# A change to a kernel

A Trainium2 kernel in raw Bass. Each change is traced through the code before it is run; then its result is given, and at the end why.

## The inputs

From the reference program:

~~~python
D_MODEL = 2048
BATCH = 1
SEQ = 512
DEPTH = 1
D_CONV = D_MODEL // 2
CONV_WIDTH = 31
D_POOL = D_MODEL // 2
POOL_WINDOWS = (2, 4, 8, 16)
N_POOL_GROUPS = len(POOL_WINDOWS)
POOL_GROUP_DIM = D_POOL // N_POOL_GROUPS
N_BRANCHES = 2
D_IN_PROJ = 2 * D_CONV + D_POOL + N_BRANCHES * D_MODEL
D_FF = 5632
FFN_CONV_WIDTH = 3
PLE_DIM = 256
EPS = 1e-6
kernel_name = "hybrid_conformer_pool_gated_block"
_drawn_inputs = setup_inputs
def setup_inputs(seed: int = 0) -> dict:
    key = jax.random.key(seed)
    ks = jax.random.split(key, 32)
    nrm = lambda k, shape, scale: jax.random.normal(k, shape, jnp.float32) * scale
    gain = lambda k, n: 1.0 + 0.01 * jax.random.normal(k, (n,), jnp.float32)
    return {
        "x": nrm(ks[0], (BATCH, SEQ, D_MODEL), 1.0),
        "p": nrm(ks[1], (DEPTH, BATCH, SEQ, PLE_DIM), 1.0),
        "mix_pre_g": gain(ks[2], D_MODEL),
        "w_in": nrm(ks[3], (D_MODEL, D_IN_PROJ), D_MODEL ** -0.5),
        "conv_a_w": nrm(ks[4], (CONV_WIDTH, D_CONV), CONV_WIDTH ** -0.5),
        "conv_a_b": nrm(ks[5], (D_CONV,), 0.01),
        "ln_a_g": gain(ks[6], D_CONV),
        "ln_a_b": nrm(ks[7], (D_CONV,), 0.01),
        "w_a_out": nrm(ks[8], (D_CONV, D_MODEL), D_CONV ** -0.5),
        "pool_w": nrm(ks[9], (N_POOL_GROUPS, POOL_GROUP_DIM, POOL_GROUP_DIM), POOL_GROUP_DIM ** -0.5),
        "pool_scale": 1.0 + 0.1 * jax.random.normal(ks[10], (D_POOL,), jnp.float32),
        "w_b_out": nrm(ks[11], (D_POOL, D_MODEL), D_POOL ** -0.5),
        "w_o": nrm(ks[12], (D_MODEL, D_MODEL), D_MODEL ** -0.5),
        "mix_post_g": gain(ks[13], D_MODEL),
        "ffn_pre_g": gain(ks[14], D_MODEL),
        "w_up": nrm(ks[15], (D_MODEL, 2 * D_FF), D_MODEL ** -0.5),
        "conv_f_w": nrm(ks[16], (FFN_CONV_WIDTH, 2 * D_FF), FFN_CONV_WIDTH ** -0.5),
        "conv_f_b": nrm(ks[17], (2 * D_FF,), 0.01),
        "w_down": nrm(ks[18], (D_FF, D_MODEL), D_FF ** -0.5),
        "ffn_post_g": gain(ks[19], D_MODEL),
        "w_ple": nrm(ks[20], (PLE_DIM, D_MODEL), PLE_DIM ** -0.5),
        "w_ple_gate": nrm(ks[21], (D_MODEL, D_MODEL), D_MODEL ** -0.5),
        "ple_post_g": gain(ks[22], D_MODEL),
    }
def setup_inputs(seed=0):
    import zlib
    import numpy as np
    out = dict(_drawn_inputs(seed))
    spreads = {}
    factors = {'mix_pre_g': 6.708,
     'conv_a_b': 23.226,
     'ln_a_g': 46.657,
     'ln_a_b': 49.544,
     'mix_post_g': 30.668,
     'ffn_pre_g': 36.441,
     'conv_f_b': 37.076,
     'ffn_post_g': 173.955,
     'ple_post_g': 200.0}
    for name, (base, spread) in spreads.items():
        noise = np.random.default_rng([zlib.crc32(name.encode()), seed]).standard_normal(out[name].shape)
        drawn = base * np.exp(spread * noise) if base else spread * noise
        out[name] = __import__('jax').numpy.asarray(drawn.astype(out[name].dtype))
    for name, factor in factors.items():
        out[name] = (out[name] * factor).astype(out[name].dtype)
    return out
~~~

## The kernel

This version passes the check below. Parts that the changes do not touch are left out, as marked.

~~~python
from contextlib import ExitStack
import numpy as np
import concourse.bass as bass
from concourse import mybir
F32 = mybir.dt.float32
F32R = mybir.dt.float32r
ALU = mybir.AluOpType
ACT = mybir.ActivationFunctionType
AX = mybir.AxisListType
P = 128
TOK = 512
BLK = TOK // P
D = 2048
DC = D // P
W = 512
NG = D // W
H = D // 2
# ... lines 18 to 27 left out
PLEC = PLE // P
# ... lines 29 to 40 left out
U_S = U_F + 4 * GRP
# ... lines 42 to 46 left out
PASSES = (4, 4, 3)
N_DOWN = PRODUCTS * NS
QUADS = FC // 4
N_PLE = N_DOWN + 2 * PRODUCTS * QUADS
ORDER = (W11, T3, T1, T2, W22, W21, T4)
def pair_units(p, h):
    quads = PASSES[p]
    if p + h == 0:
        units = [(W11, q) for q in range(quads)]
        units += [(mat, q) for q in range(quads) for mat in (T3, T1, T2)]
    else:
        units = [(mat, q) for q in range(quads) for mat in (W11, T3, T1, T2)]
    units += [(W22, q) for q in range(quads)]
    return units + [(mat, q) for q in ((3, 0, 1, 2) if quads == 4 else range(quads)) for mat in (W21, T4)]
DOWN = [(p, h, mat, q) for p in range(len(PASSES)) for h in range(2) for mat, q in pair_units(p, h)]
START = lambda p, h=0: 2 * PRODUCTS * sum(PASSES[:p]) + h * PRODUCTS * PASSES[p]
def bounds(p, h, mat):
    at = [k for k, (m, _) in enumerate(pair_units(p, h)) if m == mat]
    return at[0], at[-1]
U_D = U_S + N_DOWN
U_L = U_S + N_PLE
U_G = U_L + 4
# ... lines 69 to 79 left out
Q_O, Q_F, Q_E = HC, HC + DC, HC + 2 * DC
# ... lines 81 to 111 left out
class At:
    def __init__(self, c, i=None, k=0):
        self.c, self.i, self.k = c, i, k
    def __add__(self, n):
        return At(self.c + n, self.i, self.k)
    def value(self):
        return self.c if self.i is None or self.k == 0 else self.i * self.k + self.c
    def slot(self, n):
        assert self.k % n == 0
        return self.c % n
    def raw_count(self):
        assert self.k % RAW == 0
        return At(16 * (self.c // RAW + 1), self.i, 16 * self.k // RAW)
class Tally:
    def __init__(self, eng, sem):
        self.eng, self.sem, self.at = eng, sem, At(0)
    def __call__(self, ins):
        ins.then_inc(self.sem, 1)
        self.at = self.at + 1
    def settle(self, but=0):
        self.eng.wait_ge(self.sem, (self.at + -but).value())
    def enter(self, i, per, start=0):
        self.base = self.at.c - start * per
        self.at = At(self.base, i, per)
    def leave(self, n, per, start=0):
        assert self.at.c - self.base == per, f"the loop adds {self.at.c - self.base}, not {per}"
        self.at = At(self.base + n * per)
def build(nc, x, x_t, columns, p_t, w_in, w_a_out, pool_w, w_b_out, w_o, mix_post_g, w_up, w_down, ffn_post_g, w_ple,
# ... lines 140 to 143 left out
    rows_of = lambda a: a.rearrange("a (b t) (n f) -> t n (a b) f", t=P, f=W)
    ctx = ExitStack()
    with ctx:
        sem = lambda name: ctx.enter_context(nc.semaphore(name))
# ... lines 148 to 163 left out
        x3 = place("x3", [P, NG, BLK, W], F32, r4)
# ... lines 165 to 202 left out
        e_buf = [place(f"e_buf{n}", [P, BLK, W], F32, at) for n, at in
                 enumerate((r1 + FULL // 2, r1 + 3 * FULL // 4, r1 + FULL // 4, r5))]
        xt_raw = place("xt_raw", [P, DC, TOK], F32, r3)
        squares_out = place("squares_out", [P, NG, W], F32, r5 + D * 4)
# ... lines 207 to 218 left out
        p_hi = place("p_hi", [P, PLEC, TOK], F32R, r1)
        p_raw = place("p_raw", [P, PLEC, TOK], F32, r1 + 4096)
        p_lo = place("p_lo", [P, PLEC, TOK], F32R, r1 + 4096)
# ... lines 222 to 243 left out
        row_sum = small("row_sum", [P, BLK])
# ... lines 245 to 250 left out
        ps = ctx.enter_context(nc.psum_tensor("ps", [P, 8, TOK], F32))
# ... lines 252 to 267 left out
        blocks_done = sem("blocks_done")
        tiles_taken, dve_chain = sem("tiles_taken"), sem("dve_chain")
# ... lines 270 to 274 left out
        row_squares, row_sums_ready, x2_ready, x3_ready = (sem(n) for n in ("row_squares", "row_sums_ready", "x2_ready", "x3_ready"))
# ... lines 276 to 279 left out
        centred, squares_ready, squares_added = sem("centred"), sem("squares_ready"), sem("squares_added")
# ... lines 281 to 284 left out
        ple_taken, y_ready = sem("ple_taken"), sem("y_ready")
# ... lines 286 to 288 left out
        p_in, p_hi_ready, p_ready = sem("p_in"), sem("p_hi_ready"), sem("p_ready")
        out_done = sem("out_done")
# ... lines 291 to 298 left out
        def spread_pieces(p, mat):
            return p == len(PASSES) - 1 and mat in (T1, T2)
# ... lines 301 to 328 left out
        def _(sp):
# ... lines 330 to 332 left out
            def load(u, src, width):
                if not (u.i is None and u.c < RAW):
                    sp.wait_ge(lo_ready, (u + (1 - RAW)).value())
                    sp.sem_inc(slots_freed, 1)
                s = u.slot(RAW)
                sp.dma_start(w_raw[:, s].rearrange("p (k n) -> p k n", n=width), src).then_inc(raw_in[s], 16)
# ... lines 339 to 347 left out
            def turned_x(k):
                sp.dma_start(xt_raw[:, 2 * k:2 * k + 2], x_t[:, 2 * k:2 * k + 2]).then_inc(xt_in[k], 16)
# ... lines 350 to 356 left out
            with sp.Fori(1, HC) as c:
                win_units(At(U_A, c, 4), c + HC)
                win_units(At(U_A + 2, c, 4), c)
            with sp.Fori(0, HC) as c:
# ... lines 361 to 364 left out
                load(At(U_M1 + n), pw[:, 4 * n:4 * n + 4, :], PGD)
            half_column(At(U_M1 + 2), wb, 0, 0)
            win_units(At(U_M1 + 3), 3 * HC + DC + 1)
            half_column(At(U_M1 + 5), wb, P, 0)
            for first, start, w, gates in ((U_M1, 1, wb, 3 * HC + DC), (U_M2, 0, wa, 3 * HC)):
                with sp.Fori(start, DC // 2) as m2:
                    for j in range(2):
                        win_units(At(first + 3 * j, m2, 6), m2 * 2 + (gates + j))
                        half_column(At(first + 3 * j + 2, m2, 6), w, m2 * (2 * P) + j * P, 0)
            with sp.Fori(0, NG) as n:
                for v in range(DC // 2):
                    rows(At(U_O + v, n, 8), wo, 2 * v, n)
            def up_unit(u, col, h):
                load(u, w_up[bass.ds(col, 1), h].rearrange("c p (k n) -> (c p) k n", n=P), P)
            for h in range(2):
                for j in range(2):
                    up_unit(At(U_F + 2 * h + j), j * FC, h)
            for c in range(1, GRP):
                for j in range(2):
                    for h in range(2):
                        up_unit(At(U_F + 4 * c + 2 * j + h), j * FC + c, h)
            def ring_free(n):
                if n < 4:
                    sp.wait_ge(squares_ready, Q_O + DC)
                    if n == 3:
                        sp.wait_ge(spread_done, 4)
                elif n < 6:
                    sp.wait_ge(lo_ready, U_S)
                elif n < RING:
                    sp.wait_ge(units_done, U_S + n - RING + 1)
                else:
                    sp.wait_ge(units_done, U_S + PREVIOUS[n] + 1)
            def load_unit(n, src):
                ring_free(n)
                sp.dma_start(ring_raw[SLOT[n]][:], src).then_inc(ring_in[SLOT[n]], 16)
            def load_rows(n, w, k, col):
                ring_free(n)
                sp.dma_start(ring_raw[SLOT[n]].rearrange("p (k n) -> p k n", n=W),
                             w[:, k:k + 2, col * W:(col + 1) * W]).then_inc(ring_in[SLOT[n]], 16)
            for g in range(NS):
                n, gate, val = PRODUCTS * g, GRP + g, FC + GRP + g
                load_unit(n + W11, w_up[gate, 0])
                load_unit(n + W22, w_up[val, 1])
                load_unit(n + T1, w_up[val, 0])
                load_unit(n + T3, w_up[val, 0])
                load_unit(n + W21, w_up[gate, 1])
            for i, (p, h, mat, q) in enumerate(DOWN):
                quad = sum(PASSES[:p]) + q
                if mat in (W11, W21) or mat == T2 and p + h == 0:
                    load_unit(N_DOWN + i, w_down[quad, 1 if mat == W21 else 0, 2 * h])
                elif mat in (W22, T3):
                    load_unit(N_DOWN + i, w_down[quad, 1, 2 * h + 1])
                elif mat == T1:
                    load_unit(N_DOWN + i, w_down[quad, 0, 2 * h + 1])
            for n in range(NG):
                load_rows(U_L - U_S + n, wpl, 0, n)
# ... lines 421 to 430 stand in the diff
            nc.gpsimd.memset(ident[:], 0.0).then_inc(ident_zero, 1)
            pool.wait_ge(ident_zero, 1)
            nc.gpsimd.affine_select(out=ident[:], in_=ident[:], compare_op=ALU.not_equal, fill=1.0, base=0,
                                    pattern=[[-1, P]], channel_multiplier=1).then_inc(consts_ready, 1)
            nc.gpsimd.memset(ones[:], 1.0).then_inc(consts_ready, 1)
            nc.gpsimd.memset(eps[:], EPS).then_inc(consts_ready, 1)
            for t in range(PPAD):
                nc.gpsimd.memset(inv_count[:, t:t + 1], 1.0 / (t + 1)).then_inc(consts_ready, 1)
            pool.wait_ge(a_ready, HC)
            pool.dma_start(gain_o[:], on_all(mix_post_g)).then_inc(gain_o_in, 16)
            pool.wait_ge(x2_ready, NG * BLK)
            pool.dma_start(x2_dram, x2[:]).then_inc(x2_out, 16)
            def add_unit(n, src):
                pool.wait_ge(ring_in[SLOT[n]], landed(n))
                pool.dma_start(ring_raw[SLOT[n]][:], src, accum_op=ALU.add).then_inc(ring_added[SLOT[n]], 16)
            def store_block(quad, mat):
                pool.dma_start(gx_dram[quad, mat].rearrange("p (k t) -> p k t", k=2), g_blocks(quad)[mat]).then_inc(gx_out[quad % 2], 16)
            def store_products(c):
                quad = c // 4
                if c % 4 == 1:
                    pool.wait_ge(ff_ready, c + 1)
                    store_block(quad, W11)
                if c % 4 == 3:
                    pool.wait_ge(ff_ready, c + 1)
                    store_block(quad, W21)
                    store_block(quad, T4)
                    for k, mat in enumerate((T1, T3, T2, W22)):
                        pool.wait_ge(gsum_ready, 4 * quad + k + 1)
                        store_block(quad, mat)
            for c in range(GRP):
                if c == GRP - 2:
                    add_unit(T1, w_up[GRP, 0])
                    add_unit(T3, w_up[FC + GRP, 1])
                store_products(c)
            for g in range(NS):
                n = PRODUCTS * (g + 1)
                if g < NS - 1:
                    add_unit(n + T1, w_up[GRP + g + 1, 0])
                    add_unit(n + T3, w_up[FC + GRP + g + 1, 1])
                if g > 0:
                    store_products(GRP + g - 1)
            def load_blocks(p, mat):
                first, quads = sum(PASSES[:p]), PASSES[p]
                if spread_pieces(p, mat):
                    for q in range(quads):
                        pool.dma_start(piece(p, mat, q, raw=True)[:, 1], gx_dram[first + q, mat]).then_inc(xd_in[mat], 16)
                else:
                    pool.dma_start(xd_raw[mat][:, 0:quads, 1], gx_dram[first:first + quads, mat].rearrange("q p f -> p q f")).then_inc(xd_in[mat], 16)
            def add_down(i):
                if i < len(DOWN) and adds(N_DOWN + i):
                    p, h, mat, q = DOWN[i]
                    add_unit(N_DOWN + i, w_down[sum(PASSES[:p]) + q, 0, 2 * h + 1])
            def store_part(p, h, k):
                pair, buffer = 2 * p + h, (0, 2, 1, 3)[k]
                pool.wait_ge(d_taken, PRODUCTS * pair + (6, 5, 7, 4)[k])
                to = part_dram[h, k].rearrange("p (a f) -> p a f", a=2)
# ... lines 487 to 505 left out
            for i, (p, h, mat, q) in enumerate(DOWN):
                pair, quads = 2 * p + h, PASSES[p]
# ... lines 508 to 519 left out
                if h == 1 and nxt < len(PASSES):
# ... lines 521 to 532 left out
                    if at == 7 * quads - 4:
# ... lines 534 to 539 left out
                if p < len(PASSES) - 1:
# ... lines 541 to 544 left out
                    if at == 7 * quads - 1:
# ... lines 546 to 555 left out
                if i >= START(2, 1) + 12 and i < START(2, 1) + 14 or i > START(2, 1) + 14 and i <= START(2, 1) + 16:
                    n = i - START(2, 1) - 12 - (1 if i > START(2, 1) + 14 else 0)
                    pool.dma_start(x3[:, n], x2_dram[:, n]).then_inc(x2_in[n], 16)
                if i == START(2, 1) + 14:
                    pool.dma_start(p_raw[:], p_t.rearrange("(k q) t -> q k t", q=P)).then_inc(p_in, 16)
# ... lines 561 to 564 left out
        def _(pe):
# ... lines 566 to 579 left out
            def tile(u, t, hi, lo, chunks=DC, arrives=None, bank=None, banks=4, between=None):
                bank_free(t, banks)
                for k in range(chunks):
# ... lines 583 to 588 left out
                    chunk_products(ps[:, t.slot(4) if bank is None else bank], u + k // 8, k, hi, lo, chunks)
            def turn(src, base, c, bank0):
# ... lines 591 to 593 left out
                for b in range(BLK):
                    mm = pe.transpose(ps[:, bank0 + q, b * P:(b + 1) * P], src[:, n, b, q * P:(q + 1) * P], ident[:])
                mm.then_inc(turned, 1)
            def first_products(u, base, k, tile_bank):
                pe.wait_ge(turned_split, base + k + 1)
                for j in range(2):
                    if k % 8 == 0:
                        pe.wait_ge(lo_ready, u + 2 * (k // 8) + j + 1)
                    chunk_products(ps[:, tile_bank + j], At(u + 2 * (k // 8) + j), k, xg_hi, xg_lo, DC)
# ... lines 603 to 613 left out
            def rows(u, t, bank0, x_hi, x_lo, chunks, wait=None, ahead=None, by_block=0):
# ... lines 615 to 617 left out
                for v, b in order:
# ... lines 619 to 626 left out
                    for kk in range(2):
                        k, o = 2 * v + kk, ps[:, bank0 + b]
# ... lines 629 to 637 left out
            def spread(n, bank):
                pe.wait_ge(diag_ready, n - 1)
                for b in range(BLK):
                    mm = pe.matmul(ps[:, bank, b * P:(b + 1) * P], ones[:], diag[:, b], start=True, stop=True)
# ... lines 642 to 646 left out
            pe.matmul(ps[:, 7], ones[:], acc[:], start=True, stop=True).then_inc(spread_done, 1)
# ... lines 648 to 655 left out
            for c in range(HC):
# ... lines 657 to 664 left out
                for k in range(2):
                    at = (2 * (g % 2) + k) * PGD + mo * P
                    last = products(ps[:, MAP_BANKS[c]], u.slot(SLOTS), slice(at, at + P),
# ... lines 668 to 681 left out
            def mean():
                pe.wait_ge(mean_sum_ready, 1)
                pe.matmul(ps[:, 7], ones[:], acc[:], start=True, stop=True).then_inc(spread_done, 1)
            def variance():
                pe.wait_ge(squares_added, HC)
                for b in range(BLK):
                    mm = pe.matmul(ps[:, 4, b:b + 1], acc[:, b * P:(b + 1) * P], ones[:, 0:1], start=True, stop=True)
# ... lines 689 to 701 left out
            def up(u, t, first=False):
                for w in range(2 if first else 0, 2 * GRP):
                    if first and w == 2 * GRP - 1:
                        pe.wait_ge(tiles_taken, T_F + 1)
                    tile(u + 2 * w, t + w, xg_hi, xg_lo, bank=w, banks=8,
                         between=(lambda: spread(3, 7)) if first and w == 2 else None)
            up(At(U_F), At(T_F), first=True)
# ... lines 709 to 717 left out
            def product(g, idx):
# ... lines 719 to 729 left out
                o, s, w_low = ps[:, idx, 0:TOKH], (U_S + n) % SLOTS, ring_lo[SLOT[n]]
# ... lines 731 to 752 left out
            def down(i):
# ... lines 754 to 756 left out
                first, final = i - START(p, h) == ends[0], i - START(p, h) == ends[1]
                if first:
# ... lines 759 to 768 left out
                for k in range(2):
                    cols = slice(k * W, (k + 1) * W)
                    for b in range(2):
                        o, tok = ps[:, 2 * (g % 4) + b], slice(k * TOKH + b * P, k * TOKH + (b + 1) * P)
                        pe.matmul(o, x_tile[:, 0, tok], w_hi[:, s, cols], start=first and k == 0, stop=False)
# ... lines 774 to 778 left out
            pe.wait_ge(p_ready, 1)
            for n in range(NG):
# ... lines 781 to 784 left out
                else:
                    pe.wait_ge(ple_taken, 4 * (n - 1))
                rows(At(U_L + n), None, 4 * ((n + 1) % 2), p_hi, p_lo, PLEC, by_block=1)
            def turns(v):
                n = {0: 0, 1: 1, 3: 2, 5: 3}.get(v)
                if n is not None:
                    pe.wait_ge(x3_ready, BLK * (n + 1))
                    for c in range(4 * n, 4 * n + 4):
                        if c < 4:
                            pe.wait_ge(ple_taken, 4 * (NG - 2) + c + 1)
                        turn(x3, 2 * DC, c, 4)
            for n in range(NG):
                if n == 0:
                    pe.wait_ge(ple_taken, 4 * NG)
# ... lines 799 to 804 left out
        def _(act):
            f = act.activation
            def split(u):
# ... lines 808 to 811 left out
                f(w_hi[:, u.slot(SLOTS)], w_raw[:, u.slot(RAW)], ACT.Copy).then_inc(hi_ready, 1)
            def split_ring(n):
# ... lines 814 to 819 left out
                f(w_hi[:, (U_S + n) % SLOTS], raw_of(n), ACT.Copy).then_inc(hi_ready, 1)
            def step(u, ahead=True):
                act.wait_ge(units_done, (u + 1).value())
                if ahead:
                    split(u + SLOTS)
            def standard_deviation(total, src, blocks=slice(0, BLK)):
                f(std[:, blocks], src, ACT.Sqrt, bias=eps[:], scale=1.0 / total).then_inc(std_ready, 1)
            def row_squares_of(src, done):
                for b in range(BLK):
                    if done + b > 0:
                        act.wait_ge(row_squares, done + b)
                    f(squares_out[:], src[:, :, b], ACT.Square, accum_out=row_sum[:, b:b + 1]).then_inc(row_squares, 1)
                act.wait_ge(row_squares, done + BLK)
            def turned_high(base, c, bank0, dst, scale):
                act.wait_ge(turned, base - DC + c + 1)
                f(dst[:, c], ps[:, bank0 + c % 4], ACT.Identity, scale=scale).then_inc(turned_hi, 1)
            def block_done(b, before, end):
                if b < BLK - 1:
                    act.wait_ge(blocks_done, before + b + 1)
                else:
                    act.wait_ge(units_done, end)
            def load_table(function):
                f(unused[:], eps[:], function).then_inc(table_loaded, 1)
            def tile_squares(src, b, n, k):
                act.wait_ge(squares_ready, k)
                f(sq[:, 0] if k < Q_F else sq_t[:], src, ACT.Square, accum_out=sums[:, b, n:n + 1]).then_inc(squares_ready, 1)
# ... lines 846 to 871 left out
            f(tmp[:], ps[:, 7], ACT.Sqrt, bias=eps[:], scale=1.0 / D).then_inc(std_ready, 1)
# ... lines 873 to 886 left out
            for c in range(HC):
# ... lines 888 to 890 left out
                f(pooled_hi[:, c], pool_f[:], ACT.Copy).then_inc(pooled_hi_ready, 1)
# ... lines 892 to 903 left out
            for n in range(2):
                act.wait_ge(units_done, U_M1 + n + 1)
                for c in range(4 * n, 4 * n + 4):
                    f(mixed_hi[:, c], ps[:, MAP_BANKS[c]], ACT.Identity,
# ... lines 908 to 920 left out
            def layer_norm_factors():
                act.wait_ge(sums_done, 1)
                standard_deviation(H, ps[:, 4, 0:BLK])
# ... lines 924 to 936 left out
            def conv_branch_high():
                for c in range(HC):
                    act.wait_ge(silu_ready, c + 1)
                    f(a_hi[:, c], a_conv[:, c, PAD:], ACT.Copy).then_inc(a_hi_ready, 1)
            def merged_high(chunks):
                for c in chunks:
                    act.wait_ge(merged_ready, c + 1)
                    f(xg_hi[:, c], merged[:, c], ACT.Copy).then_inc(merged_hi_ready, 1)
# ... lines 945 to 955 left out
            for n in range(NG):
                act.dma_start(x2[:, n], rows_of(x)[:, n]).then_inc(x_back, 16)
            for n in range(NG):
# ... lines 959 to 963 left out
                for b in range(BLK):
                    if by_block:
                        block_done(b, 0, U_O + 8 * NG)
                    tile_squares(ps[:, 4 * ((n + 1) % 2) + b], b, n, Q_O + 4 * n + b)
                    if by_block and b >= BLK - 2:
                        act.wait_ge(row_sums_ready, b - 1)
                        blocks = slice(0, b + 1) if b == BLK - 2 else slice(b, BLK)
                        standard_deviation(D, row_sum[:, blocks], blocks)
# ... lines 972 to 979 left out
            standard_deviation(D, row_sum[:])
# ... lines 981 to 991 left out
            def high_sum(dst, src, k):
                act.wait_ge(s_ready, k + 1)
                f(dst[:], src[:], ACT.Copy).then_inc(s_hi_ready, 1)
# ... lines 995 to 1019 left out
            def block_high(p, mat):
                quads = PASSES[p]
                if spread_pieces(p, mat):
                    act.wait_ge(xd_in[mat], 16 * (p + quads))
                    for q in range(quads):
                        ins = f(piece(p, mat, q)[:, 0], piece(p, mat, q, raw=True)[:, 1], ACT.Copy)
                else:
                    act.wait_ge(xd_in[mat], 16 * (p + 1))
                    ins = f(xd[mat][:, 0:quads, 0], xd_raw[mat][:, 0:quads, 1], ACT.Copy)
# ... lines 1029 to 1033 left out
                act.wait_ge(gate_scaled, c - GRP + 1)
                first_tap(gate_c, up_gate, c, 0)
            for g in range(NS):
                n, before = PRODUCTS * g, GRP + g - 1
                if g > 0:
                    step_ring(n - 1)
                    val_tap(before)
                    step_ring(n)
                    gate_tap(before)
                else:
                    step_ring(n)
                step_ring(n + 1)
                if g > 0:
                    act.wait_ge(c_taken, PRODUCTS * g)
                else:
                    act.wait_ge(gx_out[0], g_stored(0))
                f(p1[:], ps[:, W11, 0:TOKH], ACT.Copy).then_inc(p1_ready, 1)
                step_ring(n + 2)
                if g > 0:
                    gelu(before)
                step_ring(n + 3)
                step_ring(n + 4)
                step_ring(n + 5)
            act.wait_ge(xd_in[W11], 16)
            f(xd[W11][:, 0:2, 0], xd_raw[W11][:, 0:2, 1], ACT.Copy).then_inc(half_hi_ready, 1)
            f(xd[W11][:, 2:4, 0], xd_raw[W11][:, 2:4, 1], ACT.Copy).then_inc(xd_hi_ready, 1)
            step_ring(N_DOWN - 1)
            val_tap(FC - 1)
            gate_tap(FC - 1)
            block_high(0, T3)
            gelu(FC - 1)
            def squares_of(h, k):
                n, b0 = 2 * h + k % 2, 2 * (k // 2)
                for b in range(b0, b0 + 2):
                    tile_squares(f_acc[:, n, b], b, n, Q_F + 8 * h + {3: 0, 1: 2, 0: 4, 2: 6}[k] + b - b0)
            for i, (p, h, mat, q) in enumerate(DOWN):
                pair, quads, at = 2 * p + h, PASSES[p], i - START(p, h)
                step_ring(N_DOWN + i)
                if at == bounds(p, h, W11)[1]:
                    if pair == 0:
                        act.wait_ge(ff_ready, FC)
                    elif pair < 5:
                        act.wait_ge(c_out[0], 16 * pair)
                    else:
                        act.wait_ge(d_taken, PRODUCTS * 4 + 6)
                    s = 2 * (PRODUCTS * pair % 4)
                    f(cb[0][:], ps[:, s:s + 2], ACT.Copy).then_inc(d_first, 1)
                if i in PREPARED:
                    block_high(*PREPARED[i])
                if p == len(PASSES) - 1:
                    if at == 4 * quads + 3:
                        act.wait_ge(f_done, 2 * h + 1)
                        squares_of(h, 3)
                    if at == 5 * quads + 1:
                        act.wait_ge(f_done, 2 * h + 2)
                        squares_of(h, 1)
                    if h == 1 and at == 1:
# ... lines 1091 to 1112 stand in the diff
            for c in range(DC):
                turned_high(2 * DC, c, 4, x3_hi, 1.0)
                if c == 1:
                    step(At(U_L + NG - 1))
                if c % 4 == 3 and c > 4:
                    step(At(U_G + c // 4 - 1))
            for n in range(NG - 1):
                for v in range(3 if n == 0 else 0, DC // 2):
                    u = U_G + 8 * n + v
                    step(At(u), ahead=u + SLOTS < U_END)
                for b in range(BLK):
                    if 4 * n + b >= 2:
                        act.wait_ge(tiles_taken, T_G + 4 * n + b - 1)
                    f(sig_t[b % 2][:], ps[:, 4 * (n % 2) + b], ACT.Sigmoid).then_inc(sigmoid_ready, 1)
                for b in range(BLK):
                    act.wait_ge(tiles_taken, T_G + 4 * n + b + 1)
                    tile_squares(e_buf[n][:, b], b, n, Q_E + 4 * n + b)
            n = NG - 1
            for v in range(DC // 2 - SLOTS):
                step(At(U_G + 8 * n + v))
            for b in range(BLK):
                block_done(b, 3 + 3 * NG, U_END)
                act.wait_ge(tiles_taken, T_G + 4 * n + b - 1)
                f(sig_t[b % 2][:], ps[:, 4 * (n % 2) + b], ACT.Sigmoid).then_inc(sigmoid_ready, 1)
                act.wait_ge(tiles_taken, T_G + 4 * n + b + 1)
                tile_squares(e_buf[n][:, b], b, n, Q_E + 4 * n + b)
                if b == 1:
                    act.wait_ge(row_sums_ready, 4)
                    standard_deviation(D, row_sum[:, 0:2], slice(0, 2))
                if b == 2:
                    act.wait_ge(row_sums_ready, 5)
                    standard_deviation(D, row_sum[:, 2:3], slice(2, 3))
            act.wait_ge(row_sums_ready, 6)
            standard_deviation(D, row_sum[:, 3:4], slice(3, 4))
        @block.vector
        def _(dve):
            op = Tally(dve, dve_chain)
            as_f32 = lambda ap: ap.bitcast(F32)
            flat = lambda ap: ap.rearrange("p a t -> p (a t)")
            def step(u):
                split(u + SLOTS)
            def split(u):
                if u.i is None and u.c >= U_S:
                    split_ring(u.c - U_S)
                    return
                dve.wait_ge(hi_ready, (u + 1).value())
                s = u.slot(SLOTS)
                dve.tensor_tensor(w_lo[:, s], w_raw[:, u.slot(RAW)], as_f32(w_hi[:, s]), ALU.subtract).then_inc(lo_ready, 1)
            def split_ring(n):
                if N_DOWN <= n < N_DOWN + START(0, 1) and mat_of(n) == T3:
                    down_sums(n, n + 2)
                if n >= N_DOWN and mat_of(n) == W21:
                    fourth_down(n)
                if n >= N_DOWN and mat_of(n) == T2:
                    dve.wait_ge(units_done, U_S + PREVIOUS[n] + 1)
                dve.wait_ge(hi_ready, U_S + n + 1)
                dve.tensor_tensor(low_of_unit(n), raw_of(n), as_f32(w_hi[:, (U_S + n) % SLOTS]), ALU.subtract).then_inc(lo_ready, 1)
            def down_sums(n, first):
                q = DOWN[n - N_DOWN][3]
                dve.wait_ge(ring_in[SLOT[first]], landed(first))
                dve.wait_ge(ring_in[SLOT[n + 1]], landed(n + 1))
                w11 = ring_raw[SLOT[first]][:]
# ... lines 1175 to 1186 left out
            def scale_tile(dst, t, bank=None):
                dve.tensor_tensor(dst, ps[:, t.slot(4) if bank is None else bank], r_bc[:], ALU.mult).then_inc(tiles_taken, 1)
            def token_factors(n, blocks=slice(0, BLK)):
                dve.wait_ge(std_ready, n)
                op(dve.reciprocal(rstd[:, blocks], std[:, blocks]))
                op.settle()
# ... lines 1193 to 1196 left out
            def factors_spread(k, bank, dst):
                dve.wait_ge(spread_done, k)
                op(dve.tensor_copy(dst[:], ps[:, bank]))
                op.settle()
            def low(dst, src, hi, done):
                dve.tensor_tensor(dst, src, as_f32(hi), ALU.subtract).then_inc(done, 1)
# ... lines 1203 to 1206 left out
            def sum_groups(squares, blocks=slice(0, BLK)):
                dve.wait_ge(squares_ready, squares)
                dve.tensor_reduce(row_sum[:, blocks], sums[:, blocks], AX.X, ALU.add).then_inc(row_sums_ready, 1)
# ... lines 1210 to 1234 left out
            op.settle()
            op(dve.memset(a_conv[:, :, 0:PAD], 0.0))
            op(dve.memset(acc[:], 0.0))
            op.settle()
            def conv_taps(c, first, last):
                chunk = lambda k: flat(a_conv[:, bass.ds(c, 1), k:k + TOK])
                both = (conv_acc[:], sq[:, 1])
                for k in range(first, last):
                    weight = par[:, bass.ds(c + (C_CAW + k * HC), 1)]
                    op.settle(but=1 if k > 0 else 0)
# ... lines 1245 to 1251 left out
                if last == CONV_W:
                    op.settle()
                    op(dve.tensor_tensor(chunk(PAD), both[0], both[1], ALU.add))
                    op.settle()
# ... lines 1256 to 1261 left out
            def glu_chunks(i, js):
                for j in js:
                    taps = ((7, 13), (13, 19), (19, 26), (26, CONV_W)) if j == 1 else ((0, 0), (0, 0), (0, 0), (0, 7))
                    straight = isinstance(i, int)
                    at = lambda first, k: At(first + i * k) if straight else At(first, i, k)
# ... lines 1267 to 1287 left out
            def pooled_low(c):
                dve.wait_ge(pooled_hi_ready, c + 1)
                low(pooled_lo[:, c], pool_f[:], pooled_hi[:, c], pooled_ready)
            TAPS_B = (0, 6, 12, 17, 22, 25, 28, 30, CONV_W)
            for c in range(HC):
# ... lines 1293 to 1301 left out
                while have < w:
                    dst = s_pool[:, have.bit_length() % 2]
                    op.settle()
                    op(dve.tensor_tensor(dst[:, 2 * have - 1:], s[:, 2 * have - 1:], s[:, have - 1:PPAD + TOK - have], ALU.add))
                    s, have = dst, 2 * have
                op.settle()
                op(dve.tensor_tensor(pool_f[:, 0:w - 1], s[:, PPAD:PPAD + w - 1], inv_count[:, 0:w - 1], ALU.mult))
                op.settle()
# ... lines 1310 to 1313 left out
            def gated(dst, t, sigmoids, done):
                dve.wait_ge(sigmoid_ready, sigmoids.value())
                dve.tensor_tensor(dst, ps[:, t.slot(4)], sig[:], ALU.mult).then_inc(done, 1)
# ... lines 1317 to 1322 left out
            for n in range(2):
                for c in range(4 * n, 4 * n + 4):
                    dve.wait_ge(mixed_hi_ready, c + 1)
                    scaled_low(mixed_lo[:, c], ps[:, MAP_BANKS[c]], param(C_PSC, At(c)), mixed_hi[:, c], mixed_ready)
# ... lines 1327 to 1355 left out
            op.settle()
# ... lines 1357 to 1360 left out
            for j in range(4):
# ... lines 1362 to 1369 left out
                if j == 0:
                    dve.wait_ge(spread_done, 2)
                    op(dve.tensor_copy(tmp[:], ps[:, 7]))
                    op(dve.memset(acc[:], 0.0))
                    op.settle()
# ... lines 1375 to 1402 left out
            def conv_branch_low():
                for c in range(HC):
                    dve.wait_ge(a_hi_ready, c + 1)
                    low(a_lo[:, c], a_conv[:, c, PAD:], a_hi[:, c], a_ready)
            def merged_low(chunks):
                for c in chunks:
                    dve.wait_ge(merged_hi_ready, c + 1)
                    low(xg_lo[:, c], merged[:, c], xg_hi[:, c], merged_split)
# ... lines 1411 to 1422 left out
            def with_gain_o(n, b):
                dve.wait_ge(squares_ready, Q_O + 4 * n + b + 1)
                dve.tensor_tensor(og[:, n, b], ps[:, 4 * ((n + 1) % 2) + b], gain_o[:, n], ALU.mult).then_inc(tiles_taken, 1)
# ... lines 1426 to 1431 left out
            sum_groups(Q_O + DC - 1, slice(0, last))
# ... lines 1433 to 1439 left out
            for b in range(BLK):
                if b == last:
                    sum_groups(Q_O + DC, slice(last, BLK))
# ... lines 1443 to 1445 left out
            for c in range(DC):
                dve.wait_ge(turned_hi, DC + c + 1)
                scaled_low(xg_lo[:, c], ps[:, 4 + c % 4], param(C_FFNPRE, At(c)), xg_hi[:, c], turned_split)
# ... lines 1449 to 1460 left out
            def sum_1():
                dve.wait_ge(turned_split, 2 * DC)
                op(dve.tensor_tensor(s3_raw[:], part(xg_hi, first_half, far), part(xg_lo, first_half, far), ALU.add))
                op.settle()
                op(dve.tensor_tensor(s1_raw[:], s3_raw[:], part(xg_hi, second_half, far), ALU.subtract))
                op.settle()
# ... lines 1467 to 1475 left out
            def last_taps(dst, src, c, j, taps, tally, between=None):
# ... lines 1477 to 1481 left out
                op.settle()
                tally(dve.scalar_tensor_tensor(out=dst[:], in0=src[:, 2:2 + TOK], scalar=weight(2), in1=dst[:], op0=ALU.mult, op1=ALU.add))
            gate_done = lambda ins: ins.then_inc(gate_conv_ready, 1)
            def product(c):
                op.settle()
# ... lines 1487 to 1518 left out
            def sum_7():
# ... lines 1520 to 1523 left out
                op.settle()
                dve.tensor_tensor(s7_raw[:], s7_raw[:], part(xg_lo, first_half, near), ALU.subtract).then_inc(s_ready, 1)
            def sum_2():
                dve.wait_ge(s_ready, 1)
                op(dve.tensor_tensor(s2_raw[:], part(xg_lo, first_half, near), s1_raw[:], ALU.subtract))
                op.settle()
                dve.tensor_tensor(s2_raw[:], s2_raw[:], part(xg_hi, first_half, near), ALU.add).then_inc(s_ready, 1)
            def sum_3():
                dve.wait_ge(s_ready, 3)
                op(dve.tensor_tensor(s3_raw[:], part(xg_lo, second_half, near), s2_raw[:], ALU.subtract))
                op.settle()
                dve.tensor_tensor(s3_raw[:], s3_raw[:], part(xg_hi, second_half, near), ALU.add).then_inc(s_ready, 1)
            def low_sum(dst, src, hi, k):
                dve.wait_ge(s_hi_ready, k + 1)
                low(dst[:], src[:], hi[:], s_split)
# ... lines 1539 to 1579 left out
            ps_of = lambda idx: ps[:, idx, 0:TOKH]
# ... lines 1581 to 1633 left out
            def block_low(p, mat):
                dve.wait_ge(xd_hi_ready, PRODUCTS * p + ORDER.index(mat) + 1)
                quads = PASSES[p]
                if spread_pieces(p, mat):
                    for q in range(quads):
                        ins = dve.tensor_tensor(piece(p, mat, q)[:, 1], piece(p, mat, q, raw=True)[:, 1],
                                                as_f32(piece(p, mat, q)[:, 0]), ALU.subtract)
                else:
                    ins = dve.tensor_tensor(xd[mat][:, 0:quads, 1], xd_raw[mat][:, 0:quads, 1], as_f32(xd[mat][:, 0:quads, 0]), ALU.subtract)
# ... lines 1643 to 1653 left out
            block_low(0, T3)
            product(FC - 1)
            def part_of(pair, mat):
                at = 2 * ((PRODUCTS * pair + ORDER.index(mat)) % 4)
                return ps[:, at:at + 2]
            def take_second(pair):
                dve.wait_ge(d_first, pair + 1)
                if pair > 0:
                    dve.wait_ge(c_out[1], 16 * min(pair, 4))
                else:
                    dve.wait_ge(gx_out[0], g_stored(QUADS - 1))
                dve.tensor_tensor(cb[1][:], part_of(pair, T2), cb[0][:], ALU.subtract).then_inc(d_taken, 1)
            def take_first(pair):
                dve.wait_ge(d_taken, PRODUCTS * pair + 1)
                if pair > 0:
                    dve.wait_ge(c_out[2], 16 * min(pair, 4))
                dve.tensor_tensor(cb[2][:], part_of(pair, T1), cb[1][:], ALU.add).then_inc(d_taken, 1)
                dve.tensor_tensor(cb[1][:], part_of(pair, T3), cb[1][:], ALU.add).then_inc(d_taken, 1)
            def take_third(pair):
                if pair > 0:
                    dve.wait_ge(c_out[3], 16 * min(pair, 4))
                dve.wait_ge(d_taken, PRODUCTS * pair + 2)
                dve.tensor_tensor(cb[3][:], part_of(pair, T3), cb[2][:], ALU.add).then_inc(d_taken, 1)
            def add_far_parts(pair):
                dve.wait_ge(d_taken, PRODUCTS * pair + 4)
                dve.wait_ge(f_in[4 * (pair % 2) + 3], 16)
                dve.tensor_tensor(f_part(pair % 2, 3), f_part(pair % 2, 3), cb[3][:], ALU.add).then_inc(f_done, 1)
                dve.wait_ge(f_in[4 * (pair % 2) + 2], 16)
                op(dve.tensor_tensor(cb[1][:], cb[1][:], f_part(pair % 2, 2), ALU.subtract))
            def add_near_part(pair):
                dve.wait_ge(f_in[4 * (pair % 2)], 16)
                op(dve.tensor_tensor(cb[0][:], cb[0][:], f_part(pair % 2, 0), ALU.add))
            def take_other(pair):
                dve.tensor_tensor(cb[2][:], part_of(pair, W22), cb[2][:], ALU.add).then_inc(d_taken, 1)
                if pair >= 4:
                    dve.wait_ge(d_taken, PRODUCTS * pair + 5)
                    dve.wait_ge(f_in[4 * (pair % 2) + 1], 16)
                    dve.tensor_tensor(f_part(pair % 2, 1), f_part(pair % 2, 1), cb[2][:], ALU.add).then_inc(f_done, 1)
            def take_near(pair):
                op.settle()
                to = f_part(pair % 2, 0) if pair >= 4 else cb[0][:]
                dve.tensor_tensor(to, part_of(pair, W21), cb[0][:], ALU.add).then_inc(d_taken, 1)
            def take_far(pair):
                dve.wait_ge(d_taken, PRODUCTS * pair + 3)
                to = f_part(pair % 2, 2) if pair >= 4 else cb[1][:]
                dve.tensor_tensor(to, part_of(pair, T4), cb[1][:], ALU.subtract).then_inc(d_taken, 1)
            def gains(h, k):
                n, b0 = 2 * h + k % 2, 2 * (k // 2)
                for b in range(b0, b0 + 2):
                    dve.wait_ge(squares_ready, Q_F + 8 * h + {3: 0, 1: 2, 0: 4, 2: 6}[k] + b - b0 + 1)
                    op(dve.tensor_tensor(f_acc[:, n, b], f_acc[:, n, b], gain_f[:, n], ALU.mult))
            for i, (p, h, mat, q) in enumerate(DOWN):
                pair, quads, at = 2 * p + h, PASSES[p], i - START(p, h)
                if i in (1, 2):
                    block_sums(QUADS - 1, i - 1)
                split_ring(N_DOWN + i + SLOTS)
# ... lines 1710 to 1715 stand in the diff
                    take_first(pair)
                    take_third(pair)
                if pair >= 4:
                    if at == 4 * quads + 1:
                        add_far_parts(pair)
                    if at == 5 * quads:
                        add_near_part(pair)
                if at == 5 * quads - 1:
                    take_other(pair)
                if at == 7 * quads - 2:
                    take_near(pair)
                if at == 7 * quads - 1:
# ... lines 1728 to 1743 stand in the diff
                dve.wait_ge(x2_in[n], 16)
# ... lines 1745 to 1750 stand in the diff
            for c in range(DC):
                dve.wait_ge(turned_hi, 2 * DC + c + 1)
                low(x3_lo[:, c], ps[:, 4 + c % 4], x3_hi[:, c], turned_split)
                if c == 1:
                    step(At(U_L + 3))
                if c in (3, 7):
                    x3_group(2 + c // 4)
                if c % 4 == 3 and c > 4:
                    step(At(U_G + c // 4 - 1))
            def gate_p(n, b):
                dve.wait_ge(sigmoid_ready, G_G + 4 * n + b + 1)
                dve.tensor_tensor(e_buf[n][:, b], e_buf[n][:, b], sig_t[b % 2][:], ALU.mult).then_inc(tiles_taken, 1)
            def with_gain_e(n, b):
                dve.wait_ge(squares_ready, Q_E + 4 * n + b + 1)
                op(dve.tensor_tensor(e_buf[n][:, b], e_buf[n][:, b], gain_e[:, n], ALU.mult))
            for n in range(NG):
                for v in range(3 if n == 0 else 0, DC // 2):
                    if U_G + 8 * n + v + SLOTS < U_END:
                        step(At(U_G + 8 * n + v))
                if n == NG - 1:
                    continue
                for b in range(BLK):
                    gate_p(n, b)
                if n == 0:
                    dve.wait_ge(gain_e_in, 16)
                for b in range(BLK):
                    with_gain_e(n, b)
            n = NG - 1
            def finish(b, groups=range(NG)):
                for m in groups:
                    add_rows(x3[:, m, b], e_buf[m][:, b], b, x3[:, m, b], y_ready)
            first, second = range(NG // 2), range(NG // 2, NG)
            for b in range(2):
                gate_p(n, b)
                with_gain_e(n, b)
            sum_groups(Q_E + 4 * n + 2, slice(0, 2))
            token_factors(7, slice(0, 2))
            finish(0)
            gate_p(n, 2)
            finish(1, first)
            sum_groups(Q_E + 4 * n + 3, slice(2, 3))
# ... lines 1792 to 1799 stand in the diff
            token_factors(9, slice(3, 4))
            finish(3)
NAMES = ["x", "x_t", "columns", "p", "w_in", "w_a_out", "pool_w", "w_b_out", "w_o", "mix_post_g", "w_up", "w_down",
         "ffn_post_g", "w_ple", "w_ple_gate", "ple_post_g"]
COLUMNS = ["mix_pre_g", "ffn_pre_g", "conv_a_b", "ln_a_g", "ln_a_b", "pool_scale", "conv_a_w", "conv_f_b", "conv_f_w"]
def kernel(**inputs):
    import concourse.bacc as bacc
    from concourse.bass_utils import run_bass_kernel_spmd
    nc = bacc.Bacc("TRN2", target_bir_lowering=False, num_devices=1)
    arrays, args = {}, []
    for name in NAMES:
        if name == "columns":
            a = np.concatenate([np.asarray(inputs[k]).reshape(-1, P) for k in COLUMNS]).T
        elif name == "x_t":
            a = np.asarray(inputs["x"]).reshape(TOK, DC, P).transpose(2, 1, 0)
        else:
            a = inputs[name]
        a = np.ascontiguousarray(a)
        if name in ("w_up", "w_in"):
            chunks = a.shape[1] // P
            a = a.reshape(2, HC, P, chunks, P).transpose(3, 0, 2, 1, 4)
            a = np.ascontiguousarray(a).reshape(chunks, 2, P, UNIT)
        if name == "w_down":
            a = a.reshape(QUADS, 2, 2, P, NG, W).transpose(0, 1, 4, 3, 2, 5)
            a = np.ascontiguousarray(a).reshape(QUADS, 2, NG, P, UNIT)
        if name == "p":
            a = np.ascontiguousarray(a.reshape(TOK, PLE).T)
        arrays[f"in_{name}"] = a
        args.append(nc.dram_tensor(f"in_{name}", a.shape, mybir.dt.from_np(a.dtype), kind="ExternalInput").ap())
    out = nc.dram_tensor("out_0", (1, TOK, D), F32, kind="ExternalOutput").ap()
    build(nc, *args, out)
    r = run_bass_kernel_spmd(nc, [arrays], core_ids=[0])
    return r.results[0]["out_0"]
~~~

## The check

Each version is built for the chip and then run in the instruction-level simulator with its race detector on. The run must end, and the outputs must be finite and agree with the reference within bounds. A version can fail by a data race, a semaphore race, a deadlock, NaN or inf, wrong values, a read of memory that it has not written, or a refusal by the build. The simulator fills memory that was never written with NaN and refuses most reads of bytes that still belong to an earlier tile. The race detector takes semaphore waits and drains, with what follows from them, as order. Queue order serves between TensorE's matmuls and transposes, except in the row-tile case below; on another engine it does not order a compute instruction's write after an earlier compute instruction's read, whatever the distance. It also counts as data races, when nothing orders them, two engines on one PSUM bank and 32-partition quadrant, reads included; two matmuls from different row tiles of one tiling mode into one bank and quadrant; and two Pool instructions in which different Q7 cores both read or both write the same 16 partitions, the cores being counted from each operand's start partition. A wait on an engine's compute instruction covers its earlier compute instructions. Most reads of SBUF or PSUM bytes last written under another tensor's name are refused, padding included.

## Change 1, to the kernel above

~~~diff
--- before.py
+++ after.py
@@ -421,10 +421,13 @@
             for n in range(NG):
                 for v in range(DC // 2):
                     load_rows(U_G - U_S + 8 * n + v, wpg, 2 * v, n)
-            for b in range(BLK):
+            for b in range(BLK - 1):
                 sp.wait_ge(y_ready, NG * (b + 1))
                 sp.dma_start(rows_of(out)[:, :, b], x3[:, :, b]).then_inc(out_done, 16)
-            sp.wait_ge(out_done, 16 * BLK)
+            for n in range(NG):
+                sp.wait_ge(y_ready, NG * (BLK - 1) + n + 1)
+                sp.dma_start(rows_of(out)[:, n, BLK - 1], x3[:, n, BLK - 1]).then_inc(out_done, 16)
+            sp.wait_ge(out_done, 16 * (BLK - 1 + NG))
         @block.gpsimd
         def _(pool):
             on_all = lambda g: g.partition_broadcast(P).rearrange("p (n f) -> p n f", f=W)
@@ -1091,22 +1094,22 @@
                         act.wait_ge(d_taken, PRODUCTS * 5)
                         squares_of(0, 0)
                         squares_of(0, 2)
-                    if h == 1 and at == 5 * quads + 3:
+                    if h == 1 and at == 5 * quads + 2:
                         act.wait_ge(p_in, 16)
                         f(p_hi[:], p_raw[:], ACT.Copy).then_inc(p_hi_ready, 1)
             act.wait_ge(d_taken, PRODUCTS * 6)
             squares_of(1, 0)
             squares_of(1, 2)
-            act.wait_ge(row_sums_ready, 3)
-            standard_deviation(D, row_sum[:])
-            for n in range(NG):
-                if n < NG - 1:
-                    if n == 2:
-                        act.wait_ge(x3_ready, 1)
-                    for b in range(BLK):
-                        block_done(b, 3 + 3 * n, U_L + n + 1)
-                        f(e_buf[n][:, b], ps[:, 4 * ((n + 1) % 2) + b], ACT.Copy).then_inc(ple_taken, 1)
-                    step(At(U_L + n))
+            for n in range(NG - 1):
+                if n == 2:
+                    act.wait_ge(x3_ready, BLK + 1)
+                for b in range(BLK):
+                    block_done(b, 3 + 3 * n, U_L + n + 1)
+                    f(e_buf[n][:, b], ps[:, 4 * ((n + 1) % 2) + b], ACT.Copy).then_inc(ple_taken, 1)
+                if n == 0:
+                    act.wait_ge(row_sums_ready, 3)
+                    standard_deviation(D, row_sum[:])
+                step(At(U_L + n))
             for b in range(BLK):
                 block_done(b, 3 + 3 * (NG - 1), U_L + NG)
                 f(e_buf[NG - 1][:, b], ps[:, b], ACT.Copy).then_inc(ple_taken, 1)
@@ -1710,6 +1713,9 @@
                 ahead = N_DOWN + i + SLOTS + 1
                 if mat_of(ahead) == W11 and ahead >= N_DOWN + START(0, 1):
                     down_sums(ahead + 1, ahead)
+                if p == len(PASSES) - 1 and h == 1 and at == 5 * quads + 3:
+                    dve.wait_ge(p_hi_ready, 1)
+                    low(p_lo[:], p_raw[:], p_hi[:], p_ready)
                 dve.wait_ge(units_done, U_D + i + 1)
                 if at == 4 * quads - 1:
                     take_second(pair)
@@ -1728,16 +1734,13 @@
                     take_far(pair)
                 if i in PREPARED:
                     block_low(*PREPARED[i])
-                if p == len(PASSES) - 1 and h == 1 and at == 5 * quads + 4:
-                    dve.wait_ge(p_hi_ready, 1)
-                    low(p_lo[:], p_raw[:], p_hi[:], p_ready)
                 if p == len(PASSES) - 1 and h == 1 and at == 5 * quads + 5:
                     dve.wait_ge(gain_f_in, 16)
             for k in (3, 1, 0, 2):
                 gains(0, k)
-            for k in (3, 1, 0, 2):
+            sum_groups(Q_F + DC)
+            for k in (3, 1):
                 gains(1, k)
-            sum_groups(Q_F + DC)
             op.settle()
             token_factors(6)
             def x3_group(n):
@@ -1745,6 +1748,9 @@
                 for b in range(BLK):
                     add_rows(x3[:, n, b], f_acc[:, n, b], b, x3[:, n, b], x3_ready)
             x3_group(0)
+            for k in (0, 2):
+                gains(1, k)
+            op.settle()
             x3_group(1)
             for k in range(3):
                 step(At(U_L + k))
@@ -1792,8 +1798,9 @@
             finish(1, second)
             with_gain_e(n, 2)
             token_factors(8, slice(2, 3))
+            finish(2, range(1))
             gate_p(n, 3)
-            finish(2, first)
+            finish(2, range(1, 2))
             sum_groups(Q_E + 4 * n + 4, slice(3, 4))
             finish(2, second)
             with_gain_e(n, 3)
~~~

### Trace

1. Hunks in order.
- SP tail: output blocks 0 to 2 go out whole and block 3 goes out as four column pieces. Touches `x3`, `out`, `y_ready`, `out_done`.
- ACT, DOWN loop: the `p_hi` copy moves from `at == 5 * quads + 3` to `+ 2`. Touches `p_in`, `p_raw`, `p_hi`, `p_hi_ready`.
- ACT after the loop: the PLE copies of n=0 now precede `standard_deviation(D, row_sum[:])`; the n=2 wait grows from `x3_ready` 1 to 5.
- DVE, DOWN loop: the `p_lo` subtraction moves from the end of at=19 to at=18, before that iteration's `units_done` wait.
- DVE after the loop: `sum_groups(Q_F + DC)` precedes the h=1 gains; `gains(1, 0)` and `gains(1, 2)` follow `x3_group(0)`.
- DVE tail: `finish(2, first)` is split around `gate_p(n, 3)`.

2. SP tail. `y_ready` rises by 4 in `finish(0)`, then 2+2 for block 1, 1+1+2 for block 2, 4 for block 3. Blocks 0 to 2 wait for 4, 8 and 12; the pieces wait for 13, 14, 15 and 16. `finish(3)` runs m=0..3, so count 13+n means `x3[:, n, 3]` is written. All increments come from DVE, and a wait covers earlier DVE instructions. `rows_of(out)[:, n, 3]` is [128, 512], and so is `x3[:, n, 3]`. Seven DMAs give 112 = 16 * (3 + 4). The Trainium skill's DMA page warns that a partial count shared by several DMAs proves nothing; only the full total is awaited, so the sum is sound.

3. `p_hi` copy. For p=2, quads=3, and a pair has 21 units: 0-11 W11/T3/T1/T2, 12-14 W22, then W21 q0 15, T4 q0 16, W21 q1 17, T4 q1 18, W21 q2 19, T4 q2 20. The copy now follows `step_ring(N_DOWN + i)` at 17, which waits for that unit to be done, instead of 18. Could unit 18 still read what `p_hi` overwrites? `p_hi` covers r1 to r1+4096. A block of one quad, hi and lo of 512 fp32 each, is 4096 bytes; if an `xd` starts at r1 this is quad 0, last read by unit 16 at the latest. Unit 18 reads a q1 block. The placement of `xd` is left out. Moreover `p_raw`, at the next 4096 bytes, is already loaded by the Pool iteration of unit 14, which points to an operand finished by then. No overlap shows.

4. Can the earlier `p_in` wait close a cycle? The Pool issues `p_raw` at i=START(2,1)+14, ahead of the last two x3 loads. ACT at 17 has already issued the hi split of 17+SLOTS. A cycle would need the Pool's waits up to iteration 14 to depend on ACT work after 17. The Pool's waits there are left out, and nothing printed has that shape.

5. `p_lo` move. DVE at 18 waits for `p_hi_ready`, from ACT at 17, which needs PE unit 17. That needs its low split (DVE iteration 17-SLOTS) and its banks. Groups 40 (W21) and 41 (T4) sit in bank pairs 0 and 1, freed by T3 and T1, taken at DVE iteration 11. ACT's `f_done` 4 at 16 is met by `take_other` at 14. Nothing in ACT's path needs DVE at 18 or later, so there is no cycle. `p_lo` shares bytes with `p_raw`; `p_hi_ready` follows ACT's read of `p_raw`, and the in-place subtraction reads under the name the DMA wrote.

6. `p_ready` now comes earlier: does PE lose an order on PSUM? PLE n=0 writes banks 4-7, last used by groups 38 (T2) and 39 (W22), taken at DVE iterations 11 and 14, both before 18. PLE n=1 writes banks 0-3, used by W21, taken at 19, and T4, taken at 20. The old `p_ready` (iteration 19, after `take_near`) covered W21 but not T4, so the T4 order cannot have come from `p_ready`. The printed `ple_taken` wait is 0 for n=1, so the order must come from the left-out branch. A wait reaching T4's `d_taken` 42 also covers 41. That closes as far as the print allows.

7. ACT reorder, deadlock. ACT copies n=0 after PE's unit U_L, whose low half comes from `split_ring(N_DOWN + i + SLOTS)` inside the DOWN loop. DVE meanwhile runs `sum_groups`, which waits for squares that ACT issues before the PLE loop, so `row_sums_ready` reaches 3 unconditionally. ACT then raises `std_ready`, and `token_factors(6)` proceeds. At n=2 ACT waits for `x3_ready` 5: `x3_group(0)` gives 4, the gains need only squares already issued, and the first add of `x3_group(1)` gives 5. DVE reaches it before any `step(At(U_L + k))`; PE's turns are not needed for it. No cycle.

8. ACT reorder, memory. Previously the copy into `e_buf[0]` followed all gains through `row_sums_ready` 3. Now copies into `e_buf[0]` (r1+16384) and `e_buf[1]` (r1+24576) can overlap the h=1 gains. Do those gains touch those bytes? They use `f_acc` and `gain_f`, whose placements are left out. `e_buf[2]`, at r1+8192, is exactly 8192 bytes, the size of `gain_f`. The n=2 wait was raised to `BLK + 1`, which follows all gains, since `x3_group(1)` comes after `gains(1, 0)` and `gains(1, 2)`. That fits `gain_f` lying under `e_buf[2]`, and then the new wait protects it. Older users of `e_buf[0]` and `e_buf[1]` bytes in the DOWN phase are covered by `d_taken` 42 and PE's block counts. `e_buf[3]` at r5 comes after n=2 and so is guarded too.

9. DVE gains. `gains(h, k)` touches n = 2h + k%2: h=0 gives n=0 and 1; `gains(1, 3)` and `gains(1, 1)` give n=3; `gains(1, 0)` and `gains(1, 2)` give n=2. `x3_group(0)` needs n=0 and `x3_group(1)` n=1, both multiplied before the first `op.settle()`. Groups 2 and 3 come in the turned loop, after the second settle. Squares must see raw values: each gain waits for its own square, and `sum_groups` reads `sums`, not `f_acc`. `op` counts stay consistent because `settle` uses the running total.

10. `row_sum`, `sums`, `std`. ACT reads `row_sum` after `row_sums_ready` 3. ACT's next write of `sums` is in the gate phase, after that wait. DVE's next write of `row_sum` follows `token_factors(6)`, which waited for ACT's read. Later thresholds 4, 5 and 6 still match the sum_groups order +2, +3, +4.

11. DVE tail. `finish(2, range(1))` follows `token_factors(8)`, whose settle covers `rstd[:, 2:3]` and earlier gain operations. `gate_p(n, 3)` waits for a sigmoid that needs `tiles_taken` of `gate_p(n, 1)`, long issued. `sum_groups(Q_E + 4 * n + 4)` still follows `gate_p(n, 3)`. Groups 0, 1, then 2-3 make four increments before `finish(3)`.

12. Forecast. No fault follows from the printed lines. The riskiest new access is ACT's `e_buf` copying beside the late gains; `act.wait_ge(x3_ready, BLK + 1)` closes it for `e_buf[2]`, while left-out placements for `e_buf[0]` and `e_buf[1]` leave some room for a race. Second is the earlier `p_hi` write. A pass is expected.

Verdict before the run: it passes the check (chance of passing: 81 in 100).

### Result

The version passed the check. It also gave the right result on a Trainium2 chip.

## Why change 1 passed

A near version failed with a data race:

~~~text
RaceCondition: Single-core race (core 0)
WRITE(e_buf2_110) without proper synchronization with prior op READ(gain_f_128) which is DVE instruction #2108, but this WRITE is only synchronized with DVE instructions through #2103.
Prior Instruction I-24501 : DVE TensorTensor wait:S[squares_ready]>=38 out=[dt.float32@f_acc_60_set+4608:[[8192, 128], [1, 512]]] in=[dt.float32@f_acc_60_set+4608:[[8192, 128], [1, 512]], dt.float32@gain_f_128_set+1024:[[2048, 128], [1, 512]]] op=AluOpType.mult  update:S[dve_chain]++1
[cut]
~~~

From that version to this one:

~~~diff
--- before.py
+++ after.py
@@ -1103,5 +1103,5 @@
             for n in range(NG - 1):
                 if n == 2:
-                    act.wait_ge(x3_ready, 1)
+                    act.wait_ge(x3_ready, BLK + 1)
                 for b in range(BLK):
                     block_done(b, 3 + 3 * n, U_L + n + 1)
~~~

The tight place is ACT's copy into `e_buf[2]`. The change lets `gains(1, 0)` and `gains(1, 2)` run after `x3_group(0)`, and each reads `gain_f[:, n]` for n = 2.

The near version's message names the pair: a DVE TensorTensor that multiplies `f_acc_60_set+4608` by `gain_f_128_set+1024`, and a later WRITE of `e_buf2_110`. Offset 1024 is 2 * 512, so the reader is an n = 2 gain; 4608 is 2 * 2048 + 512, so b = 1, which belongs to `gains(1, 0)`. The WRITE is the ACT copy `f(e_buf[n][:, b], ...)` with n = 2.

With `act.wait_ge(x3_ready, 1)` the write follows only the first add of `x3_group(0)`, which comes before those gains. With `act.wait_ge(x3_ready, BLK + 1)` the count 5 is the first add of `x3_group(1)`. That add is issued after both gains and after the `op.settle()` between them. The check's rule that a wait on an engine's compute instruction covers its earlier compute instructions then orders the gain reads before the write.

Before the change, a count of 1 was enough, because all the h = 1 gains and `op.settle()` stood ahead of `x3_group(0)`.

The trace in hindsight. The forecast was right. Step 8 decided it: it inferred from sizes that `gain_f` lies under `e_buf[2]` and that count 5 follows all gains. The near version's message confirms the overlap, and the pass settles the doubt about `e_buf[0]` and `e_buf[1]` for the check.

Step 6 is right at "The old `p_ready` (iteration 19, after `take_near`)": the old subtraction stood at `at == 5 * quads + 4`, which is 19, and `take_near` is at `7 * quads - 2`, also 19, so that much holds. 

Steps 3, 4, 6 and 8 rested on left-out lines: the placement of `xd`, the Pool's waits, the branch before `ple_taken`, and the placements of `f_acc` and `gain_f`.

To carry over. When reads of a buffer are moved later on one engine, recount every semaphore threshold that lets another engine overwrite the bytes under it, and check that the awaited increment now comes after the moved reads.
